# A change to a kernel

A Trainium2 kernel in raw Bass. Each change is traced through the code before it is run; then its result is given, and at the end why.

## The inputs

From the reference program:

~~~python
D_MODEL = 2048
BATCH = 1
SEQ = 256
DEPTH = 2
N_META = 16
CONF_W = 1024
CONF_K = 31
SC_W = 1024
SC_K = 3
AB_SIZES = (CONF_W, CONF_W, SC_W, SC_W, SC_W)
AB_IN = sum(AB_SIZES)
GLA_HEADS = 4
GLA_DK = 128
GLA_DV = 256
GLA_QK = GLA_HEADS * GLA_DK
GLA_V = GLA_HEADS * GLA_DV
GLA_RANK = 16
GLA_GATE_NORM = 16.0
GLA_CHUNK = 64
GLA_SIZES = (GLA_QK, GLA_QK, GLA_V, GLA_V, GLA_RANK)
RW_HEADS = 16
RW_N = 64
RW_W = RW_HEADS * RW_N
RW_DECAY_RANK = 64
RW_A_RANK = 64
RW_G_RANK = 128
RW_SIZES = (RW_W, RW_W, RW_W, RW_DECAY_RANK, RW_A_RANK, RW_G_RANK)
GLA_COLS = sum(GLA_SIZES)
RW_COLS = sum(RW_SIZES)
CD_IN = GLA_COLS + RW_COLS
RW_GN_EPS = 64e-5
D_FF = 5632
FFN_K = 3
EPS = 1e-6
LN_EPS = 1e-5
N_EVEN = (DEPTH + 1) // 2
N_ODD = DEPTH // 2
_first_inputs = first_inputs
_narrow_inputs = first_inputs
DEPTH_2 = 1
BRANCH_WIDTH = 1024
N_BRANCH = 3
A_HEADS = 8
A_KEY = 128
A_VAL = BRANCH_WIDTH // A_HEADS
A_FDIM = A_HEADS * A_KEY
A_CHUNK = 64
B_HEADS = 8
B_CONV = 4
def setup_inputs(seed=0):
    out = dict(first_inputs(seed))
    for name, value in second_inputs(seed + 1).items():
        if name != "x":
            out[name + "_2"] = value
    return out
def setup_inputs(seed=0):
    import zlib
    import numpy as np
    out = dict(_drawn_inputs(seed))
    spreads = {}
    factors = {'ssd_d_2': 64.0}
    for name, (base, spread) in spreads.items():
        noise = np.random.default_rng([zlib.crc32(name.encode()), seed]).standard_normal(out[name].shape)
        drawn = base * np.exp(spread * noise) if base else spread * noise
        out[name] = jnp.asarray(drawn.astype(out[name].dtype))
    for name, factor in factors.items():
        out[name] = (out[name] * factor).astype(out[name].dtype)
    return out
~~~

## The kernel

This version passes the check below. Parts that the changes do not touch are left out, as marked.

~~~python
import numpy as np
import concourse.bass as bass
from concourse import mybir
F32 = mybir.dt.float32
F32R = mybir.dt.float32r
I32 = mybir.dt.int32
ALU = mybir.AluOpType
ACT = mybir.ActivationFunctionType
P = 128
D = 2048
DK = D // P
META, SEQ = 16, 256
T = META + SEQ
TILES = [(0, META), (META, P), (META + P, P)]
CW = 1024 // P
# ... lines 16 to 41 left out
TWO = dict(dt=0, xbc=1, cz=13, f=21, q=29, i=37, bx=45, az=53, bz=61, mix=69)
# ... lines 43 to 71 left out
        view = ap.rearrange("(k p) n -> p k n", p=P)[:, 0:kt, :]
# ... lines 73 to 130 left out
def build(nc, a, out):
# ... lines 132 to 174 left out
    side, _ = place("side", [P, 2048])
    eps_ones, _ = place("eps_ones", [P, P])
    at[0] = (at[0] + 703) // 1024 * 1024 + 320
    arena, arena_off = place("arena", [P, 20480])
# ... lines 179 to 183 left out
    def view(buf, first, *shape):
        n = 1
        for s in shape:
            n *= s
        v = buf[:, first:first + n]
        if len(shape) == 1:
            return v
        names = "abcd"[:len(shape)]
        return v.rearrange(f"p ({' '.join(names)}) -> p {' '.join(names)}", **dict(zip(names, shape)))
# ... lines 193 to 215 left out
    side_in = sem("side_in")
# ... lines 217 to 364 left out
    SQ_AT = {"ab_out": 18768, "down01": 17072, "cd_out": 6416, "down11": X0_AT + 2 * DK * SEQ, "out": 15400}
    sq_tile = {name: view(arena, first, 2, T) for name, first in SQ_AT.items()}
    sq_sum = {name: arena[:, first + 2 * T:first + 3 * T] for name, first in SQ_AT.items()}
    gain_tile, gain_sum = view(side, 1024, 2, T), side[:, 1024 + 2 * T:1024 + 3 * T]
    sq_made, sq_used, sq_summed = sem("sq_made"), [sem(f"sq_used{b}") for b in range(2)], sem("sq_summed")
    BEHIND = {"ab_out": 0, "down01": 1, "cd_out": 2, "down11": 3, "out": 4}
    def square_tile(act, name, i, u, per, c0):
        act.wait_ge(sq_used[u % 2], i * (per // 2) + (BEHIND[name] * (DK // 2) + u // 2 + 1))
        nc.scalar.activation(sq_tile[name][:, u % 2, c0:T], tile_of(h, u, i, per)[:, c0:T], ACT.Square).then_inc(sq_made, 1)
    def sum_squares(pool, name, c0):
        pool.wait_ge(norm_sum, (1, 2, 3, 4, 6)[BEHIND[name]])
        total, squares = sq_sum[name], sq_tile[name]
        nc.gpsimd.memset(total, 0.0)
        with pool.Fori(0, DK // 2) as i:
            for b in range(2):
                pool.drain()
                pool.wait_ge(sq_made, i * 2 + (BEHIND[name] * DK + b + 1))
                nc.gpsimd.tensor_tensor(total[:, c0:T], total[:, c0:T], squares[:, b, c0:T], ALU.add).then_inc(sq_used[b], 1)
        pool.drain().then_inc(sq_summed, 1)
    def two_squares(act, i, u):
        act.wait_ge(sq_used[u % 2], i + (BEHIND["down11"] * (DK // 2) + 1))
        x = tile_of(h, u, i, 2)[:, META:T]
        nc.scalar.activation(sq_tile["down11"][:, u % 2, META:T], x, ACT.Square)
        nc.scalar.activation(x, x, ACT.Copy, scale=col("norm_final", i * 2 + u))
        act.drain()
        nc.scalar.activation(tile_of(x0_hi, u, i, 2), x, ACT.Copy, scale=col("norm_w_2", i * 2 + u)).then_inc(x0_hi_made, 1)
        nc.scalar.activation(gain_tile[:, u % 2, META:T], x, ACT.Square).then_inc(sq_made, 1)
    def sum_two(pool):
        pool.wait_ge(norm_sum, 4)
        total, squares = sq_sum["down11"], sq_tile["down11"]
        nc.gpsimd.memset(total, 0.0)
        nc.gpsimd.memset(gain_sum, 0.0)
        with pool.Fori(0, DK // 2) as i:
            for b in range(2):
                pool.drain()
                pool.wait_ge(sq_made, i * 2 + (BEHIND["down11"] * DK + b + 1))
                nc.gpsimd.tensor_tensor(total[:, META:T], total[:, META:T], squares[:, b, META:T], ALU.add)
                nc.gpsimd.tensor_tensor(gain_sum[:, META:T], gain_sum[:, META:T], gain_tile[:, b, META:T], ALU.add).then_inc(sq_used[b], 1)
        pool.drain().then_inc(sq_summed, 1)
    def two_roots_tensor(pe):
        pe.wait_ge(sq_summed, BEHIND["down11"] + 1)
        total = sq_sum["down11"][:, META:T]
        nc.tensor.matmul(ps[:, 2, 0:SEQ], ones[:], gain_sum[:, META:T], start=True, stop=False)
        nc.tensor.matmul(ps[:, 2, 0:SEQ], eps_ones[:], total, start=False, stop=True).then_inc(norm_sum, 1)
        nc.tensor.matmul(ps[:, 3, 0:SEQ], ones[:], total, start=True, stop=True).then_inc(norm_sum, 1)
    def two_roots_scalar(act):
        nc.scalar.activation(eps[:, 12:13], eps[:, 3:4], ACT.Abs_reciprocal_sqrt)
        for n in range(2):
            act.wait_ge(norm_sum, 5 + n)
            nc.scalar.activation(roots[:, n], ps[:, 2 + n, 0:SEQ], ACT.Abs_reciprocal_sqrt, bias=eps[:, (4, 0)[n]:(4, 0)[n] + 1],
                                 scale=1.0 / D).then_inc(norm_std, 1)
    def two_norm_pool(pool):
        pool.wait_ge(norm_std, 5)
        for k in range(DK):
            mm = nc.gpsimd.tensor_tensor(x2_in[:, k], h[:, k, META:T], roots[:, 0], ALU.mult)
            if k % 4 == 3:
# ... lines 421 to 427 stand in the diff
            pe.wait_ge(sq_summed, BEHIND[behind] + 1)
            nc.tensor.matmul(ps[:, 2, 0:w], ones[:], sq_sum[behind][:, c0:T], start=True, stop=True).then_inc(norm_sum, 1)
            return
        for g in range(4):
            pe.wait_ge(norm_sq[n], g + 1)
            for k in range(4 * g, 4 * g + 4):
                mm = nc.tensor.matmul(ps[:, 2, 0:w], ones[:], xn[:, k, 0:w], start=(k == 0), stop=(k == DK - 1))
        mm.then_inc(norm_sum, 1)
    def norm_scalar(act, n, c0, split_out, behind=None, after=None, hi=x_hi):
        w = T - c0
        for g in range(4) if behind is None else ():
            t = slice(4 * g, 4 * g + 4)
            if after is not None:
                act.wait_ge(norm_xn, 4 * after + g + 1)
            nc.scalar.activation(xn[:, t, 0:w], h[:, t, c0:T], ACT.Square).then_inc(norm_sq[n], 1)
        nc.scalar.activation(eps[:, 8 + n:9 + n], eps[:, 3:4], ACT.Abs_reciprocal_sqrt)
        act.wait_ge(norm_sum, n + 1)
        nc.scalar.activation(ps[:, 3, 0:w], ps[:, 2, 0:w], ACT.Abs_reciprocal_sqrt, bias=eps[:, 0:1], scale=1.0 / D).then_inc(norm_std, 1)
        for g in range(4) if split_out else ():
            t = slice(4 * g, 4 * g + 4)
            act.wait_ge(norm_xn, 2 * n + g + 1)
            nc.scalar.activation(hi[:, t, 0:w], xn[:, t, 0:w], ACT.Copy).then_inc(norm_hi[n], 1)
    def norm_vector(dve, n, c0, gain, to=None, hi=x_hi, lo=x_lo):
        w = T - c0
        def low(g):
            t = slice(4 * g, 4 * g + 4)
            dve.wait_ge(norm_hi[n], g + 1)
            nc.vector.tensor_tensor(lo[:, t, 0:w], xn[:, t, 0:w], hi[:, t, 0:w].bitcast(F32), ALU.subtract).then_inc(norm_lo[n], 1)
        dve.wait_ge(norm_std, n + 1)
        for g in range(4):
            for k in range(4 * g, 4 * g + 4):
                mm = nc.vector.scalar_tensor_tensor(out=xn[:, k, 0:w] if to is None else to(k), in0=h[:, k, c0:T],
                                                    scalar=gain(k), in1=ps[:, 3, 0:w], op0=ALU.mult, op1=ALU.mult)
            mm.then_inc(norm_xn, 1)
            if to is None and g:
                low(g - 1)
        if to is None:
            dve.drain()
            low(3)
    FT0 = 2 * FH * HID_W[0]
    f_gate, f_val = view(arena, FT0, 2, T), view(arena, FT0 + 2 * T, 2, T)
    f_act, f_hid = view(arena, FT0 + 4 * T, 2, T), view(arena, FT0 + 6 * T, 2, T)
    f_raw, f_root = view(arena, FT0 + 8 * T, 2, T), arena[:, FT0 + 10 * T:FT0 + 11 * T]
    hid_tapped = sem("hid_tapped")
    def input_high(act, layer, t):
        c = TAIL * layer
        nc.scalar.activation(x_hi[:, t, 0:T - c], h[:, t, c:T], ACT.Copy, scale=col("norm_ffn", DK * layer + t)).then_inc(norm_hi[2 * layer + 1], 1)
    def input_low(dve, layer, t):
        c = TAIL * layer
        dve.wait_ge(norm_hi[2 * layer + 1], t + 1)
        nc.vector.scalar_tensor_tensor(out=x_lo[:, t, 0:T - c], in0=h[:, t, c:T], scalar=col("norm_ffn", DK * layer + t),
                                       in1=x_hi[:, t, 0:T - c].bitcast(F32), op0=ALU.mult, op1=ALU.subtract).then_inc(norm_lo[2 * layer + 1], 1)
    def root_scalar(act, layer):
        w = T - TAIL * layer
        nc.scalar.activation(eps[:, 9 + 2 * layer:10 + 2 * layer], eps[:, 3:4], ACT.Abs_reciprocal_sqrt)
        act.wait_ge(norm_sum, 2 * layer + 2)
# ... lines 484 to 515 left out
    def ffn_vector(dve, layer, f):
# ... lines 517 to 550 left out
        def low_input(i, s):
            dve.wait_ge(x0_hi_made, i * 2 + (s + 1))
            nc.vector.scalar_tensor_tensor(out=tile_of(x0_lo, s, i, 2), in0=tile_of(h, s, i, 2)[:, META:T],
                                           scalar=col("norm_w_2", i * 2 + s), in1=tile_of(x0_hi, s, i, 2).bitcast(F32),
                                           op0=ALU.mult, op1=ALU.subtract).then_inc(x0_lo_made, 1)
        def add(i, u):
            if u == 2 and layer and f:
                low_input(i, 0)
# ... lines 559 to 562 left out
            if u == 3 and layer and f:
                dve.drain()
                low_input(i, 1)
# ... lines 566 to 849 left out
        nc.scalar.activation(g_e, g_e, ACT.Exp, scale=-1.0)
# ... lines 851 to 855 left out
        done(nc.scalar.activation(g_x, g_cum, ACT.Exp, scale=1.0 / GLA_NORM))
        yield 12
        nc.scalar.activation(g_e, g_cum, ACT.Exp, scale=-1.0 / GLA_NORM)
# ... lines 859 to 862 left out
        done(nc.scalar.activation(g_end, g_end, ACT.Exp, scale=1.0 / GLA_NORM))
# ... lines 864 to 881 left out
        done(nc.scalar.activation(g_x, g_x, ACT.Exp, scale=-0.5))
    def gla_tensor(pe):
        done = lambda ins: ins.then_inc(gla_t, 1)
        yield 3
        pe.wait_ge(side_in, 16)
# ... lines 887 to 989 left out
        L, mult, add, sub, n = lanes[lane_n], ALU.mult, ALU.add, ALU.subtract, META
# ... lines 991 to 1065 left out
        L, mult, add, sub, n = lanes[lane_n], ALU.mult, ALU.add, ALU.subtract, P
# ... lines 1067 to 1254 left out
    def edge_tensor(pe, lane_n):
        L, n = lanes[lane_n], META
        X, Y = L.b + 1, L.b + 2
        for q in range(PAIRS_RW // 2):
# ... lines 1259 to 1266 left out
            else:
                pe.wait_ge(gla_s, GLA_S["rstd"])
                pe.wait_ge(rws_s, RWS_S["low"])
                pe.wait_ge(side_in, 64)
# ... lines 1271 to 1274 left out
            nc.tensor.matmul(ps[:, X, 0:T], side[0:64, c], z_low[0:64], start=True, stop=True)
            done(nc.tensor.matmul(ps[:, Y, 0:T], side[64:128, c], z_low[64:128], start=True, stop=True))
# ... lines 1277 to 1330 left out
    def body_tensor(pe, lane_n):
        L, n = lanes[lane_n], P
        B = L.b
        for q in range(PAIRS_RW // 2):
# ... lines 1335 to 1469 left out
            done(nc.tensor.matmul(ps[:, B, 0:CD_W], side[:, 1024 + p * P:1024 + (p + 1) * P], z_g[:, TAIL:], start=True, stop=True))
# ... lines 1471 to 1560 left out
                nc.vector.tensor_tensor(x, acc[:, 0:CD_W], x, ALU.add).then_inc(free, 1)
                for k in ([t - 2] if name == "y" and t > 1 else []) + ([t - 1, t] if name == "y" and t == DK - 1 else []):
                    input_low(dve, 1, k)
        upto = stream(dve, "mid", split_part, work)
        weave(upto, gla_vector(dve), edge_vector(dve, 0), edge_vector(dve, 1), body_vector(dve, 0), body_vector(dve, 1), cd_vector(dve))
        upto(len(ph["mid"].parts))
    def mid_tensor(pe):
        def operand(u, k):
            name, t = what(u)
            if name in ("o", "y"):
                if t == 0:
                    pe.wait_ge(cd_lo, k // 4 + 1 if name == "o" else k + 3)
                return (buf[:, k, 0:CD_W] for buf in ((xm_hi, xm_lo) if name == "o" else (yc_hi, yc_lo)))
            if u == 0 and k % 4 == 0:
                pe.wait_ge(norm_lo[2], k // 4 + 1)
            return xm_hi[:, k, 0:T], xm_lo[:, k, 0:T]
        upto = stream_tensor(pe, "mid", operand, 1)
        weave(upto, gla_tensor(pe), edge_tensor(pe, 0), edge_tensor(pe, 1), body_tensor(pe, 0), body_tensor(pe, 1))
        upto(len(ph["mid"].parts))
    S2 = SEQ
    TOKT = S2 // P
    HALF = [slice(0, 4), slice(4, 8)]
    SLOT = 2048
    def slot(n, *shape):
        buf, first = (arena, n * SLOT) if n < 10 else (spare, 0)
        return view(buf, first, *(shape or (CW, S2)))
    def log1p_vector(dve, e, s, s2, acc, step=lambda: None):
        nc.vector.tensor_scalar(s, e, 2.0, None, ALU.add)
        dve.drain()
        nc.vector.reciprocal(s, s)
        dve.drain()
        nc.vector.tensor_tensor(s, s, e, ALU.mult)
        dve.drain()
        nc.vector.tensor_tensor(s2, s, s, ALU.mult)
        nc.vector.memset(acc, 2.0 / 17)
        dve.drain()
        for n in range(15, 0, -2):
            step()
            nc.vector.tensor_tensor(acc, acc, s2, ALU.mult)
            dve.drain()
            nc.vector.tensor_scalar(acc, acc, 2.0 / n, None, ALU.add)
            dve.drain()
        nc.vector.tensor_tensor(acc, acc, s, ALU.mult)
        dve.drain()
    def kind(u):
        name = [n for n in TWO if TWO[n] <= u][-1]
        return name, u - TWO[name]
    NX, GROUPS, SH = 12, 2, 16
    PAIRS = CW // GROUPS
    ROUNDS = CW // 2
    c_x, c_z, o_c = view(arena, 4 * SLOT, NX, S2), slot(8), slot(6)
    c_dt, c_e, c_s, c_s2, c_log, c_cum, c_dec = (arena[0:SH, 3 * SLOT + 256 * n:3 * SLOT + 256 * n + 256] for n in range(7))
    c_sel = spare[0:SH, 0:4 * P].rearrange("p (a b) -> p a b", b=P)
    c_l = view(spare, 512, 4, TOKT, P)
    c_cq = view(spare, 1536, 4, P)
    c_btok, c_cb = view(arena, 2 * SLOT, TOKT, P), view(arena, 2 * SLOT + 256, TOKT, P)
    c_xtok, c_xend = view(arena, 2 * SLOT + 512, 2, TOKT, P), view(arena, 2 * SLOT + 1024, 2, P)
    c_state, c_grow = view(arena, 2 * SLOT + 1280, 2, P), view(arena, 2 * SLOT + 1536, 4, P)
    c_tok = view(arena, 3 * SLOT + 1792, 3, TOKT, SH)
    x_raw = view(arena, 2 * SLOT + 1536, 2, S2)
    x_tapped = sem("x_tapped")
    c_sq, c_std = slot(9), view(spare, 0, GROUPS, S2)
    x_tap, x_silu, dt_kept = sem("x_tap"), sem("x_silu"), sem("dt_kept")
    ssd_v, ssd_s, ssd_t = trio("ssd")
    SSD_V = order("summed", "tok", *[f"{st}{n}" for n in range(ROUNDS)
                                     for st in (*(("cb",) if n == 0 else ()), "sel", "turned0_", "turned1_", "xend", "scores0_", "scores1_", "y",
                                                *(("cb",) if n == 1 else ()))], "gated0", "gated1", "o_c")
    SSD_S = order("dt_e", "to_end", *[f"{st}{n}" for n in range(ROUNDS) for st in ("decay0_", "decay1_", "state")], "cz", "squared", "rstd")
    SSD_T = order("tok", *[f"{st}{n}" for n in range(ROUNDS)
                           for st in (*(("cb",) if n == 0 else ()), "turned0_", "turned1_", "state", "mixed", *(("cb",) if n == 1 else ()))], "sums")
    SSD_AT = [20 + 12 * n for n in range(ROUNDS)]
    SSD_END = 20 + 12 * ROUNDS
    NH2 = CW
    h_q, h_b, h_a, h_k, h_v, h_z = slot(0), slot(1), slot(3, NH2 * TOKT, P), slot(4), slot(7), slot(8)
    h_e = [slot(2), slot(5)]
    level_mask = view(side, 0, 8, P)
    HB = 4
    h_vtok, h_ktok = view(arena, 5 * SLOT, HB * TOKT, P), view(arena, 5 * SLOT + 1024, HB, P)
    h_state = view(arena, 5 * SLOT + 1536, HB, P)
    h_o, h_sq, h_rstd = slot(1), slot(3), slot(4)
    hg_v, hg_s, hg_t = trio("hg")
    STEPS = 2 * (1 + len(LEVELS))
    HG_V = order(*[f"{st}{n + 2 * (st == 'd')}" for n in range(STEPS) for st in ("m", "d") if n >= 2 or st == "d"], "ready0", "ready1")
    HG_S = order("k", "log0", "log1", *[f"e{n}" for n in range(2, STEPS + 2)])
    HG_T = order(*[f"x{n}" for n in range(STEPS)])
    HG_READY = (76, 78, 80, 82)
    HG_AT = [86 + 2.3 * n for n in range(STEPS + 1)]
    hh_v, hh_s, hh_t = trio("hh")
    HH_V = order("ktok0", "state0", "ktok1", "state1", "o_a0", "o_a1")
    HH_S = order("vtok0", "out0", "squared0", "rstd0", "silu", "vtok1", "out1", "squared1", "rstd1")
    HH_T = order(*[f"{st}{g}" for g in range(2) for st in ("turned", "states", "mixed", "sums")])
    HH_AT = [HG_AT[STEPS] + 2 + 9 * g for g in range(2)]
    LRU_AT = HH_AT[1] + 9
    def blocks(buf, half, m):
        return buf[:, HALF[half]].rearrange("p a b -> p (a b)").rearrange("p (n j) -> p n j", j=2 * m)
    l_xc, l_r, l_i, l_h, l_z = slot(9), slot(4), slot(1), slot(3), slot(10)
    l_u = slot(5)
    LRU_STEP = [LRU_AT + 6.5 + 1.3 * n for n in range(12)]
    l_lam = view(lam_at, 0, 5, CW)
    wx, wa = view(side, 0, CW, P), view(side, 1024, CW, P)
    lru_v, lru_s, lru_t = trio("lru")
    LRU_V = order("log_a0", "log_a1", "used0", "used1", "o_b")
    LRU_S = order("lambda", "gates0", "gates1", "a0", "a1", "silu")
    LRU_T = order("gates0", "gates1")
    CAT_HI = {n: nc.alloc_sbuf_tensor_at(f"cat_hi{n}", [P, CW, S2], F32R, offset=arena_off + 4 * SLOT * at_) for n, at_ in ((2, 2), (0, 0), (1, 9))}
    CAT_LO = {n: nc.alloc_sbuf_tensor_at(f"cat_lo{n}", [P, CW, S2], F32R, offset=at_) for n, at_ in
              ((2, arena_off + 4 * SLOT * 6), (0, arena_off + 4 * SLOT * 8), (1, x_off + 8 * DK * SEQ))}
    CAT = {2: slot(6), 0: slot(8), 1: slot(10)}
    gate = view(arena, 7 * SLOT, 4, S2)
    cat_hi_made, cat_lo_made, summed = sem("cat_hi_made"), sem("cat_lo_made"), sem("summed")
    def cat_high(act, n):
        for t in HALF:
            nc.scalar.activation(CAT_HI[n][:, t], CAT[n][:, t], ACT.Copy).then_inc(cat_hi_made, 1)
    def cat_low(dve, n):
        for half, t in enumerate(HALF):
            dve.wait_ge(cat_hi_made, 2 * BRANCHES.index(n) + half + 1)
            nc.vector.tensor_tensor(CAT_LO[n][:, t], CAT[n][:, t], CAT_HI[n][:, t].bitcast(F32), ALU.subtract).then_inc(cat_lo_made, 1)
    def gate_scalar(act, u, g):
        result_ready(act, ph["two"], 0, u)
        if g >= 4:
            act.wait_ge(summed, g - 3)
        nc.scalar.activation(gate[:, g % 4], ps[:, bank("two", u), 0:S2], ACT.Tanh, scale=0.5).then_inc(drained[bank("two", u)], 1)
    def branch_vector(dve, u, g):
        x = h[:, MIX[g][1], META:]
        if MIX[g][0] == BRANCHES[0]:
            if g == 0:
                dve.wait_ge(x2_xn, 4)
                dve.wait_ge(norm_std, 6)
            nc.vector.tensor_tensor(x, x, roots[:, 1], ALU.mult)
        result_ready(dve, ph["two"], 0, u)
        result_out(dve, "two", 0, u - 1)
        nc.vector.scalar_tensor_tensor(out=gate[:, g % 4], in0=gate[:, g % 4], scalar=1.0, in1=ps[:, bank("two", u), 0:S2],
                                       op0=ALU.add, op1=ALU.mult).then_inc(drained[bank("two", u)], 1)
        dve.drain()
        nc.vector.scalar_tensor_tensor(out=x, in0=gate[:, g % 4], scalar=0.5, in1=x, op0=ALU.mult, op1=ALU.add).then_inc(summed, 1)
    def two_scalar(act):
        keep = {"cz": c_z, "f": h_b, "q": h_q, "i": h_v, "az": h_z, "bz": l_z}
        def high_input(g):
            act.wait_ge(x2_xn, g + 1)
            for k in range(4 * g, 4 * g + 4):
                mm = nc.scalar.activation(x2_hi[:, k], x2_in[:, k], ACT.Copy, scale=col("norm_w_2", k))
            mm.then_inc(norm_hi[5], 1)
        def silu(n):
            if TWO["xbc"] + n < SWITCH:
                act.wait_ge(x_tapped, n + 1)
            else:
                result_out(act, "two", 0, TWO["xbc"] + n)
            nc.scalar.activation(c_x[:, XBC[n]], c_x[:, XBC[n]], ACT.Silu, bias=col("ssd_conv_b_2", XBC[n])).then_inc(x_silu, 1)
        def work(u):
            name, t = kind(u)
            acc = ps[:, bank("two", u), 0:S2]
            if name == "mix":
                g = t // 2
                if t % 2 == 0:
                    gate_scalar(act, u, g)
                elif MIX[g][0] == BRANCHES[-1]:
# ... lines 1717 to 1724 stand in the diff
                nc.scalar.activation(c_e, c_dt, ACT.Abs, bias=small[:, 0:1])
                nc.scalar.activation(l_lam[:, 0], cols("rglru_lambda_2", CW), ACT.Abs)
                act.drain()
                nc.scalar.activation(c_e, c_e, ACT.Exp, scale=-1.0).then_inc(ssd_s, 1)
                nc.scalar.activation(l_lam[:, 0], l_lam[:, 0], ACT.Exp, scale=-1.0).then_inc(lru_s, 1)
                return
            if u < SWITCH:
                result_out(act, "two", 0, u)
                acc = x_raw[:, u % 2]
            else:
                result_ready(act, ph["two"], 0, u)
            if name == "xbc":
                nc.scalar.activation(c_x[:, XBC[t]], acc, ACT.Copy, scale=col("ssd_conv_w_2", 3 * NX + XBC[t])).then_inc(x_tap, 1)
                if t:
                    silu(t - 1)
            elif name == "bx":
                nc.scalar.activation(l_xc[:, t], acc, ACT.Identity, scale=col("rglru_conv_w_2", 3 * CW + t),
                                     bias=col("rglru_conv_b_2", t)).then_inc(x_tap, 1)
            else:
                if name == "cz" and t == 0:
                    silu(NX - 1)
                nc.scalar.activation(keep[name][:, t], acc, ACT.Copy).then_inc(drained[bank("two", u)], 1)
# ... lines 1747 to 1756 stand in the diff
                nc.scalar.activation(c_grow[:, h2], ps[:, 2 + e].rearrange("p (a b) -> p a b", b=S2)[:, :, P:], ACT.Exp)
                done(nc.scalar.activation(c_l[:, h2], c_l[:, h2], ACT.Exp))
            upto(at + 6)
            act.wait_ge(ssd_t, SSD_T[f"state{n}"])
            done(nc.scalar.activation(c_state, ps[:, 5, 0:S2].rearrange("p (a b) -> p a b", b=P), ACT.Copy))
        upto(SSD_END - 2)
        done(nc.scalar.activation(c_z, c_z, ACT.Silu))
        upto(SSD_END + 1)
        for half, t in enumerate(HALF):
            act.wait_ge(ssd_v, SSD_V[f"gated{half}"])
            mm = nc.scalar.activation(c_sq[:, t], c_x[:, t], ACT.Square)
        done(mm)
        upto(SSD_END + 4)
        act.wait_ge(ssd_t, SSD_T["sums"])
        nc.scalar.activation(c_std, ps[:, 2, :].rearrange("p (a b) -> p a b", b=S2), ACT.Ln, bias=eps[:, 0:1], scale=1.0 / 512)
        act.drain()
        done(nc.scalar.activation(c_std, c_std, ACT.Exp, scale=-0.5))
        done = lambda ins: ins.then_inc(hg_s, 1)
        upto(HG_READY[0])
        act.wait_ge(ssd_v, SSD_V["o_c"])
        for half, t in enumerate(HALF):
            upto(HG_READY[0] + half)
            mm = nc.scalar.activation(h_k[:, t], h_b[:, t], ACT.Sigmoid, scale=-1.0)
        done(mm)
        for half, t in enumerate(HALF):
            upto(HG_READY[1] + half)
            nc.scalar.activation(h_e[0][:, t], h_b[:, t], ACT.Abs)
        act.drain()
        for half, t in enumerate(HALF):
            upto(HG_READY[2] + half)
            nc.scalar.activation(h_e[0][:, t], h_e[0][:, t], ACT.Exp, scale=-1.0)
        act.drain()
        for half, t in enumerate(HALF):
            upto(HG_READY[3] + half)
            done(nc.scalar.activation(h_e[0][:, t], h_e[0][:, t], ACT.Ln, bias=eps[:, 3:4]))
        for n in range(2, STEPS + 2):
            upto(HG_AT[n - 2] + 1)
            act.wait_ge(hg_v, HG_V[f"d{n}"])
            if n < STEPS:
                m, e = LEVELS[n // 2 - 1], blocks(h_e[n // 2 % 2], n % 2, LEVELS[n // 2 - 1])
                nc.scalar.activation(e[:, :, 0:m], e[:, :, 0:m], ACT.Exp, scale=-1.0)
                done(nc.scalar.activation(e[:, :, m:], e[:, :, m:], ACT.Exp))
            else:
                e, b = h_e[0][:, HALF[n % 2]], h_b[:, HALF[n % 2]]
                nc.scalar.activation(e[:, :, 0:P], e[:, :, 0:P], ACT.Exp)
                done(nc.scalar.activation(e[:, :, P:], b[:, :, P:], ACT.Exp))
        done = lambda ins: ins.then_inc(hh_s, 1)
        for g, at in enumerate(HH_AT):
            upto(at + 1)
            act.wait_ge(hh_t, HH_T[f"turned{g}"])
            done(nc.scalar.activation(h_vtok, ps[:, 2:4].rearrange("p a (b c) -> p (a b) c", c=P), ACT.Copy))
            if g == 0:
                act.wait_ge(hg_v, HG_V["ready1"])
                cat_high(act, 2)
            upto(at + 5)
            act.wait_ge(hh_t, HH_T[f"mixed{g}"])
            done(nc.scalar.activation(h_o[:, HALF[g]], ps[:, 6:8].rearrange("p a (b c) -> p (a b) c", c=S2), ACT.Copy))
            act.drain()
            done(nc.scalar.activation(h_sq[:, HALF[g]], h_o[:, HALF[g]], ACT.Square))
            upto(at + 7)
            act.wait_ge(hh_t, HH_T[f"sums{g}"])
            r = h_rstd[:, HALF[g]]
            nc.scalar.activation(r, ps[:, 2:4].rearrange("p a (b c) -> p (a b) c", c=S2), ACT.Ln, bias=eps[:, 0:1], scale=1.0 / P)
            act.drain()
            done(nc.scalar.activation(r, r, ACT.Exp, scale=-0.5))
            if g == 0:
                done(nc.scalar.activation(h_z, h_z, ACT.Silu))
        upto(HH_AT[1] + 11)
        act.wait_ge(hh_v, HH_V["o_a1"])
        cat_high(act, 0)
        done = lambda ins: ins.then_inc(lru_s, 1)
        for half, t in enumerate(HALF):
            upto(LRU_AT + 1 + 3 * half)
            act.wait_ge(lru_t, LRU_T[f"gates{half}"])
            for first, dst, bias in ((2 + 4 * half, l_r, "rglru_ba_2"), (4 - 2 * half, l_i, "rglru_bx_2")):
                for k in range(4):
                    mm = nc.scalar.activation(dst[:, 4 * half + k], ps[:, first + k // 2, (k % 2) * S2:(k % 2 + 1) * S2], ACT.Sigmoid,
                                              bias=col(bias, 4 * half + k))
                if dst is l_r:
                    upto(LRU_AT + 2 + 3 * half)
            done(mm)
        for half, t in enumerate(HALF):
            upto(LRU_STEP[half])
            act.wait_ge(lru_v, LRU_V[f"log_a{half}"])
            nc.scalar.activation(l_i[:, t], l_r[:, t], ACT.Tanh)
        for half, t in enumerate(HALF):
            upto(LRU_STEP[2 + half])
            nc.scalar.activation(l_r[:, t], l_r[:, t], ACT.Exp)
        act.drain()
        for half, t in enumerate(HALF):
            upto(LRU_STEP[4 + half])
            nc.scalar.activation(l_u[:, t], l_i[:, t], ACT.Ln, bias=eps[:, 3:4], scale=-1.0)
        act.drain()
        for half, t in enumerate(HALF):
            upto(LRU_STEP[6 + half])
            nc.scalar.activation(l_u[:, t], l_u[:, t], ACT.Exp, scale=-0.5)
        act.drain()
        for half, t in enumerate(HALF):
            upto(LRU_STEP[8 + half])
            done(nc.scalar.activation(l_i[:, t], l_i[:, t], ACT.Sqrt, scale=-2.0))
        for half, t in enumerate(HALF):
            upto(LRU_STEP[10 + half])
            mm = nc.scalar.activation(l_z[:, t], l_z[:, t], ACT.Silu)
        done(mm)
        upto(LRU_STEP[11] + 2)
        act.wait_ge(lru_v, LRU_V["o_b"])
        cat_high(act, 1)
        upto(len(ph["two"].parts))
    def two_vector(dve):
        taps = {"xbc": (c_x, XBC, "ssd_conv_w_2", NX), "bx": (l_xc, range(CW), "rglru_conv_w_2", CW)}
# ... lines 1867 to 1874 stand in the diff
                nc.vector.tensor_tensor(c_dt, acc[0:SH], roots[0:SH, 0], ALU.mult).then_inc(drained[bank("two", u)], 1)
            if name in taps:
                buf, tiles, weight, n = taps[name]
                dst = buf[:, tiles[t]]
                if u < SWITCH:
                    result_ready(dve, ph["two"], 0, u)
                    nc.vector.tensor_tensor(x_raw[:, u % 2], acc, roots[:, 0], ALU.mult).then_inc(drained[bank("two", u)], 1)
                    acc = x_raw[:, u % 2]
                    dve.drain()
                dve.wait_ge(x_tap, t + 1 + (NX if name == "bx" else 0))
                for back in range(1, CONV_K):
                    mm = nc.vector.scalar_tensor_tensor(out=dst[:, back:], in0=acc[:, 0:S2 - back], scalar=col(weight, (3 - back) * n + tiles[t]),
                                                        in1=dst[:, back:], op0=ALU.mult, op1=ALU.add)
                    if back < CONV_K - 1:
                        dve.drain()
                mm.then_inc(x_tapped if u < SWITCH else drained[bank("two", u)], 1)
            elif name == "mix" and t % 2:
                branch_vector(dve, u, t // 2)
        upto = stream(dve, "two", split_part, work)
        def low_input(g):
            dve.wait_ge(norm_hi[5], g + 1)
            for k in range(4 * g, 4 * g + 4):
                mm = nc.vector.scalar_tensor_tensor(out=x2_lo[:, k], in0=x2_in[:, k], scalar=col("norm_w_2", k), in1=x2_hi[:, k].bitcast(F32),
                                                    op0=ALU.mult, op1=ALU.subtract)
            mm.then_inc(norm_lo[5], 1)
        done = lambda ins: ins.then_inc(ssd_v, 1)
        upto(6)
        dve.wait_ge(ssd_s, SSD_S["dt_e"])
        dve.wait_ge(seg_made, 3)
        moved = [12]
        def step():
            moved[0] += 1
            upto(moved[0] // 2)
        log1p_vector(dve, c_e, c_s, c_s2, c_log, step)
        nc.vector.tensor_scalar(c_dt, c_dt, small[:, 0:1], 0.0, ALU.add, ALU.max)
        dve.drain()
        nc.vector.tensor_tensor(c_dt, c_dt, c_log, ALU.add)
        dve.drain()
        upto(11)
        nc.vector.tensor_scalar(c_s, c_dt, small[:, 2:3], None, ALU.mult)
        dve.drain()
        nc.vector.tensor_tensor_scan(c_cum, seg[0:SH, 0:S2], c_s, 0.0, ALU.mult, ALU.add)
        dve.drain()
        cum = c_cum.rearrange("p (a b) -> p a b", b=P)
        done(nc.vector.tensor_tensor(c_dec.rearrange("p (a b) -> p a b", b=P), cum[:, :, P - 1:].to_broadcast([SH, TOKT, P]), cum, ALU.subtract))
        upto(12)
        dve.wait_ge(lru_s, LRU_S["lambda"])
        log1p_vector(dve, l_lam[:, 0], l_lam[:, 1], l_lam[:, 2], l_lam[:, 3])
        nc.vector.tensor_scalar(l_lam[:, 4], cols("rglru_lambda_2", CW), -1.0, 0.0, ALU.mult, ALU.max)
        dve.drain()
        nc.vector.tensor_tensor(l_lam[:, 3], l_lam[:, 3], l_lam[:, 4], ALU.add)
        dve.drain()
        nc.vector.tensor_scalar(l_lam[:, 3], l_lam[:, 3], -8.0, None, ALU.mult)
        upto(18)
        dve.wait_ge(ssd_t, SSD_T["tok"])
        done(nc.vector.tensor_copy(c_tok, ps[:, 5, 0:3 * TOKT * SH].rearrange("p (a b c) -> p a b c", a=3, b=TOKT)))
        def scores(g):
            dve.wait_ge(ssd_t, SSD_T[f"cb{g}"])
            nc.vector.tensor_copy(c_btok, ps[:, 7, 0:S2].rearrange("p (a b) -> p a b", b=P))
            done(nc.vector.tensor_tensor(c_cb, ps[:, 7, S2:2 * S2].rearrange("p (a b) -> p a b", b=P),
                                         le[:].unsqueeze(1).to_broadcast([P, TOKT, P]), ALU.mult))
        scores(0)
        for n, at in enumerate(SSD_AT):
# ... lines 1938 to 1940 left out
            for e in range(2):
                dve.wait_ge(ssd_t, SSD_T[f"turned{e}_{n}"])
                for hh in range(2):
                    for j in range(TOKT):
                        hd = 2 * tile + 2 * e + hh
                        mm = nc.vector.tensor_scalar(c_l[:, 2 * e + hh, j], ps[:, 2 + e, hh * S2 + j * P:hh * S2 + (j + 1) * P],
                                                     c_tok[:, 0, j, hd:hd + 1], 0.0, ALU.subtract, ALU.min)
                done(mm)
            for e in range(2):
                upto(at + 2 + e)
                for j in range(TOKT):
                    for hh in range(2):
                        c0, hd = e * S2 + j * P + 64 * hh, 2 * tile + 2 * e + hh
# ... lines 1954 to 1970 left out
            for e in range(2):
                mm = nc.vector.scalar_tensor_tensor(out=c_x[:, tile + e], in0=c_x[:, tile + e], scalar=dskip[:, tile + e:tile + e + 1],
                                                    in1=ps[:, 6, e * S2:(e + 1) * S2], op0=ALU.mult, op1=ALU.add)
# ... lines 1974 to 1977 left out
        dve.wait_ge(ssd_s, SSD_S["cz"])
# ... lines 1979 to 1989 left out
        for half, t in enumerate(HALF):
# ... lines 1991 to 1994 left out
            for k in range(t.start, t.stop):
                nc.vector.tensor_tensor_scan(h_b[:, k], seg[:, 0:S2], h_e[0][:, k], 0.0, ALU.mult, ALU.add)
# ... lines 1997 to 2050 left out
        for half, t in enumerate(HALF):
            upto(LRU_AT + 2 + 3 * half)
            dve.wait_ge(lru_s, LRU_S[f"gates{half}"])
            nc.vector.tensor_tensor(l_r[:, t], l_r[:, t], l_lam[:, 3, t].unsqueeze(2).to_broadcast([P, 4, S2]), ALU.mult)
# ... lines 2055 to 2073 left out
    def two_tensor(pe):
        def operand(u, k):
# ... lines 2076 to 2083 left out
            if u < SWITCH:
                return x0_hi[:, k], x0_lo[:, k]
            if u == SWITCH and k % 4 == 0:
                pe.wait_ge(norm_lo[5], k // 4 + 1)
            return x2_hi[:, k, 0:S2], x2_lo[:, k, 0:S2]
# ... lines 2089 to 2099 left out
        def scores(g):
            pe.wait_ge(x_silu, 2 if g == 0 else 8)
            for j in range(TOKT):
                cols_ = slice(j * P, (j + 1) * P)
                nc.tensor.transpose(ps[:, 7, cols_], c_x[:, 8 + g, cols_], ident[:])
                mm = nc.tensor.matmul(ps[:, 7, S2 + j * P:S2 + (j + 1) * P], c_x[:, 8 + g, cols_], c_x[:, 10 + g, cols_], start=True, stop=True)
            done(mm)
        scores(0)
        for n, at in enumerate(SSD_AT):
# ... lines 2109 to 2112 left out
            for e in range(2):
                for hh in range(2):
                    nc.tensor.matmul(ps[:, 2 + e, hh * S2:(hh + 1) * S2], c_sel[:, 2 * e + hh], c_cum, start=True, stop=True)
                for j in range(TOKT):
                    mm = nc.tensor.transpose(ps[:, 4, e * S2 + j * P:e * S2 + (j + 1) * P], c_x[:, tile + e, j * P:(j + 1) * P], ident[:])
# ... lines 2118 to 2127 left out
            for e in range(2):
                for hh in range(2):
                    rows = slice(64 * hh, 64 * hh + 64)
                    for j in range(TOKT):
                        acc = ps[rows, 6, e * S2 + j * P:e * S2 + (j + 1) * P]
# ... lines 2133 to 2142 left out
        for k in range(CW):
            mm = nc.tensor.matmul(ps[:, 2, (k // PAIRS) * S2:(k // PAIRS + 1) * S2], ones[:], c_sq[:, k], start=(k % PAIRS == 0), stop=(k % PAIRS == PAIRS - 1))
# ... lines 2145 to 2159 left out
        for g, at in enumerate(HH_AT):
# ... lines 2161 to 2178 left out
            for b in range(HB):
                k = HB * g + b
                for j in range(TOKT):
                    acc = ps[:, 6 + b // 2, (b % 2) * S2 + j * P:(b % 2) * S2 + (j + 1) * P]
# ... lines 2183 to 2188 left out
            for b in range(HB):
                mm = nc.tensor.matmul(ps[:, 2 + b // 2, (b % 2) * S2:(b % 2 + 1) * S2], ones[:], h_sq[:, HB * g + b], start=True, stop=True)
            done(mm)
        pe.wait_ge(side_in, 96)
        for half, t in enumerate(HALF):
# ... lines 2194 to 2198 left out
            for first, w in ((2 + 4 * half, wa), (4 - 2 * half, wx)):
                for k in range(4):
                    mm = nc.tensor.matmul(ps[:, first + k // 2, (k % 2) * S2:(k % 2 + 1) * S2], w[:, 4 * half + k], l_xc[:, 4 * half + k], start=True, stop=True)
# ... lines 2202 to 2363 left out
            pool.sem_inc(drained[b], 1)
        nc.gpsimd.memset(ident[:], 1.0)
        nc.gpsimd.memset(ones[:], 1.0)
        nc.gpsimd.memset(eps_ones[:], EPS)
        for n, e in enumerate((EPS, LN_EPS, GN_EPS, 1.0, EPS * EPS)):
            nc.gpsimd.memset(eps[:, n:n + 1], e)
        triangle(pool, ident[:], P, 1, 0)
        triangle(pool, ident[:], P, -1, 0)
        pool.drain().then_inc(masks_made, 1)
        for buf in (pair_ones, le, le64):
            nc.gpsimd.memset(buf[:], 1.0)
        nc.gpsimd.memset(rw_mask[:], 1.0)
        nc.gpsimd.memset(up16[:], -1.0)
        nc.gpsimd.memset(low16[:], -1.0)
        nc.gpsimd.memset(low21[:], 1.0)
        triangle(pool, pair_ones[:], 64, 0, 0)
        triangle(pool, le[:], P, 1, 0)
        triangle(pool, le64[:], 64, 1, 0)
        for n in range(4):
            triangle(pool, rw_mask[:, n], RW_CHUNK, 1, 1 - n % 2)
        triangle(pool, up16[:], 16, 1, 1)
        triangle(pool, low16[:], 16, -1, 1)
        triangle(pool, low21[:], 32, 0, 0)
        v = low21[:].rearrange("p (a b) -> p a b", b=32)
        pool.drain()
        nc.gpsimd.affine_select(out=v, in_=v, pattern=[[-32, 4], [0, 32]], compare_op=ALU.is_ge, fill=0.0, base=-16, channel_multiplier=1)
        pool.drain()
        nc.gpsimd.memset(v[:, :, 16:], 0.0)
        pool.drain()
        nc.gpsimd.memset(ab_a[:, :, 0:CONF_K - 1], 0.0)
        nc.gpsimd.memset(ab_s[:, :, 0:SC_K - 1], 0.0)
        scan_starts(pool, [(0, 1, 1), (META, GLA_CHUNK, 4)])
    def mid_pool(pool):
        pool.dma_start(g_w2, a["cd_gla_w2"][0]).then_inc(side_in, 16)
        pool.wait_ge(side_in, 16)
        pool.dma_start(side[0:64, 0:1024], a["cd_rw_w2"][0]).then_inc(side_in, 16)
        pool.dma_start(side[64:128, 0:1024], a["cd_rw_a2"][0]).then_inc(side_in, 16)
        pool.dma_start(side[:, 1024:2048], a["cd_rw_g2"][0]).then_inc(side_in, 16)
        pool.wait_ge(gla_v, GLA_V["summed"])
        scan_starts(pool, [(0, 1, 1), (META, RW_CHUNK, SEQ // RW_CHUNK)])
        pool.wait_ge(lanes[0].bv, PAIRS_RW // 2 * len(BODY_V))
        sum_squares(pool, "cd_out", TAIL)
    def level_pool(pool):
        pool.wait_ge(norm_sum, 4)
        scan_starts(pool, [(0, P, TOKT)])
        nc.gpsimd.memset(level_mask, 1.0)
        triangle(pool, level_mask[:, 0], P, 1, 0)
        triangle(pool, level_mask[:, 0], P, -1, 0)
        for level, m in enumerate(LEVELS, 1):
            triangle(pool, level_mask[:, level], 2 * m, 0, 0)
            v = level_mask[:, level].rearrange("p (a b) -> p a b", b=2 * m)
            pool.drain()
            nc.gpsimd.affine_select(out=v, in_=v, pattern=[[2 * m, P // (2 * m)], [0, 2 * m]], compare_op=ALU.is_ge, fill=0.0,
                                    base=m - 1, channel_multiplier=-1)
            pool.drain()
            nc.gpsimd.memset(v[:, :, 0:m], 0.0)
    def two_pool(pool):
        two_norm_pool(pool)
        pool.dma_start(wa, a["rglru_wa_2"][0].rearrange("h i j -> i h j")).then_inc(side_in, 16)
        pool.wait_ge(ssd_v, SSD_V["o_c"])
        nc.gpsimd.memset(h_a, 0.0).then_inc(zeroed, 1)
        pool.wait_ge(hg_v, HG_V["ready1"])
        pool.dma_start(wx, a["rglru_wx_2"][0].rearrange("h i j -> i h j")).then_inc(side_in, 16)
        pool.wait_ge(hh_t, HH_T["turned1"])
        sum_squares(pool, "out", META)
    block = nc.Block()
    with block:
        @block.sync
        def _(sp):
            for p in ph.values():
                load_phase(sp, p, load_params if p is ph["ab"] else None)
            end_store(sp)
        @block.scalar
        def _(act):
            start_loads(act)
            start_scalar(act)
            ab_scalar(act)
            root_scalar(act, 0)
            for f in range(2):
                ffn_scalar(act, 0, f)
            meet(act, "ffn0")
            norm_scalar(act, 2, 0, True, "down01", hi=xm_hi)
            mid_scalar(act)
            root_scalar(act, 1)
            for f in range(2):
                ffn_scalar(act, 1, f)
            two_scalar(act)
            meet(act, "out")
            norm_scalar(act, 6, META, False, "out")
            end_keep(act, 1)
        @block.vector
        def _(dve):
            start_vector(dve)
            late_vector(dve)
            dve.wait_ge(seg_made, 1)
            ab_vector(dve)
            dve.wait_ge(norm_std, 2)
            for f in range(2):
                ffn_vector(dve, 0, f)
            meet(dve, "ffn0")
            norm_vector(dve, 2, 0, lambda k: col("norm_mix", DK + k), hi=xm_hi, lo=xm_lo)
            mid_vector(dve)
            dve.wait_ge(norm_std, 4)
            for f in range(2):
                ffn_vector(dve, 1, f)
            two_vector(dve)
            meet(dve, "out")
            norm_vector(dve, 6, META, lambda k: col("final_norm_w_2", k), lambda k: xn[:, k, 0:S2])
            end_keep(dve, 0)
        @block.tensor
        def _(pe):
            start_tensor(pe)
            ab_tensor(pe)
            norm_tensor(pe, 1, 0, "ab_out")
            for f in range(2):
                ffn_tensor(pe, 0, f)
            meet(pe, "ffn0")
            norm_tensor(pe, 2, 0, "down01")
            mid_tensor(pe)
# ... lines 2483 to 2513 left out
~~~

## The check

Each version is built for the chip and then run in the instruction-level simulator with its race detector on. The run must end, and the outputs must be finite and agree with the reference within bounds. A version can fail by a data race, a semaphore race, a deadlock, NaN or inf, wrong values, a read of memory that it has not written, or a refusal by the build. The simulator fills memory that was never written with NaN and refuses most reads of bytes that still belong to an earlier tile.

## Change 1, to the kernel above

~~~diff
--- before.py
+++ after.py
@@ -421,7 +421,7 @@
                 mm.then_inc(x2_xn, 1)
     roots = rw_mask[:].rearrange("p (a b) c -> p a (b c)", b=2)
     x2_in = view(arena, 0, DK, SEQ)
-    SWITCH = 6
+    SWITCH = TWO["cz"]
     def norm_tensor(pe, n, c0, behind=None):
         w = T - c0
         if behind is not None:
@@ -1717,8 +1717,8 @@
                     act.wait_ge(summed, g + 1)
                     square_tile(act, "out", 0, MIX[g][1], 2, META)
                 return
-            if 2 <= u < SWITCH:
-                high_input(u - 2)
+            if 6 <= u < 10:
+                high_input(u - 6)
             if name == "dt":
                 two_roots_scalar(act)
                 result_out(act, "two", 0, u)
@@ -1747,10 +1747,13 @@
         upto = stream(act, "two", round_part, work)
         done = lambda ins: ins.then_inc(ssd_s, 1)
         upto(16)
+        act.drain()
         act.wait_ge(ssd_v, SSD_V["summed"])
         done(nc.scalar.activation(c_dec, c_dec, ACT.Exp))
         for n, at in enumerate(SSD_AT):
             upto(at + 2)
+            if n < 1:
+                act.drain()
             for e in range(2):
                 h2 = slice(2 * e, 2 * e + 2)
                 act.wait_ge(ssd_v, SSD_V[f"turned{e}_{n}"])
@@ -1867,8 +1870,8 @@
         def work(u):
             name, t = kind(u)
             acc = ps[:, bank("two", u), 0:S2]
-            for g in {3: (0,), 4: (1,), 5: (2, 3)}.get(u, ()):
-                low_input(g)
+            if 7 <= u < 11:
+                low_input(u - 7)
             if name == "dt":
                 dve.wait_ge(norm_std, 5)
                 result_ready(dve, ph["two"], 0, u)
~~~

### Trace

1. The hunks in order.
 - `SWITCH` goes from 6 to `TWO["cz"]` = 13. Units 6 to 12 (xbc tiles 5 to 11) now multiply `x0_hi`/`x0_lo`, pass through `x_raw[:, u % 2]` and signal `x_tapped`.
 - ACT `high_input(0..3)` moves from units 2..5 to 6..9 (writes `x2_hi`, increments `norm_hi[5]`).
 - Two `act.drain()` are added, one before the `c_dec` Exp and one in SSD round 0 before the `c_grow` writes.
 - DVE `low_input(0..3)` moves from units 3, 4, 5, 5 to 7, 8, 9, 10 (writes `x2_lo`, increments `norm_lo[5]`).

2. Is the arithmetic right for units 6 to 12? `x0_hi` is h times `norm_final` times `norm_w_2`. `x2_in` is `h` (already scaled by `norm_final`) times `roots[:, 0]`, with `norm_w_2` applied in `high_input`. The root is per token, which is the free column of the PSUM result, so it may be applied afterwards: `tensor_tensor(x_raw[:, u % 2], acc, roots[:, 0], ALU.mult)`. `h` receives `roots[:, 1]` only at the mix units, from 69. The values agree.

3. One xbc unit by hand, u = 6 (t = 5).
 - DVE takes `result_ready`, writes `x_raw[:, 0]`, increments `drained`, drains, and waits `x_tap >= 6`.
 - ACT takes `result_out(act, "two", 0, 6)`, reads `x_raw[:, 0]`, writes `c_x[:, XBC[5]]` and makes `x_tap` 6.
 - DVE then runs three taps with drains between them; the third increments `x_tapped` to 6.
 - ACT calls `silu(4)`, where 1 + 4 < 13 selects `x_tapped >= 5`.
 Each side needs only a first part of the other, so no circle forms. DVE reads one PSUM operand and one SBUF operand, as the engine allows. `drained` still gains one per unit.

4. Can `x_raw[:, 0]` be overwritten at u = 8 while unit 6 reads it? ACT's read of unit 6 increments `x_tap` to 6, which DVE awaited before its taps of unit 6. DVE's own taps precede unit 7's `dve.drain()`. For u = 12 the slot is 0, last used at u = 10, and the same chain holds with `x_tap >= 10`.

5. The end of the range: at u = 13, cz t = 0 calls `silu(11)`. TWO["xbc"] + 11 = 12 < 13, so it waits `x_tapped >= 12`. Units 1 to 12 give exactly twelve increments. At bx, `u < SWITCH` is false, and `x_tap` continues from NX = 12 as coded.

6. `x_raw` is at arena 2*2048 + 1536 = 5632 to 6143, the very bytes of `c_grow`. With the range ending at 12, does the first `c_grow` write collide? It comes after `upto(22)` on ACT. `silu(11)`, earlier on ACT, waited for unit 12's last tap; the taps before that one were drained, so DVE's reads are over. ACT's own read of unit 12 is closed by the added drains. `c_xtok`, `c_xend` and `c_state` end at 5632, and `c_dt` starts at 6144, so neither touches `x_raw`.

7. `x0` must now live through unit 12. `X0_AT` is not printed. `sq_tile["down11"]` starts at `X0_AT + 8192` and with `sq_sum["down11"]` behind it takes 816 columns of a 20480 arena, so `X0_AT` is at most 11472. The earlier version read x0 through unit 5 while writing `x_raw` (5632), `c_dt` (6144) and several `c_x` tiles. Since `scores(0)` needs tiles 8 and 10 after only two silus, tile 10 (10752 to 11007) was among them. An 8192-column x0 therefore starts at 11008 or later. `c_x` ends at 8192 + 3072 = 11264. Only tile 11 could meet x0, and only if the start lay in 11008 to 11263; the line is unseen and nothing printed shows this.

8. Who else writes above 11264 before unit 12 is multiplied? `c_z` is slot 8, 16384 to 18431, and is probably inside x0. Its first write is ACT at u = 13, after `result_ready(act, ph["two"], 0, 13)`. The Trainium skill's TensorE page states that matmuls start and complete in program order, so all of unit 12's reads are over. `o_c`, `c_sq`, `gate` and the h buffers there come later still. DVE's SSD work in this window uses slots 2 and 3, `spare` and `l_lam`. This closes on unit 13's result.

9. `x2_in`, arena 0 to 4095, is now read through DVE unit 10. Slots 0 and 1 are first rewritten at f (unit 21, `h_b`) and q (unit 29). ACT reaches unit 21 after PE's unit 21, which is after unit 13, and that waited for `norm_lo[5]` up to 4, the count after `low_input(3)`. Ordered. Each `low_input(g)` increments on its fourth instruction; the lo reads of a group are on one queue, and the increment belongs to the last.

10. Which waits went with the moved blocks? DVE used to reach unit 5's end with `norm_hi[5] >= 4`, hence with Pool past `x2_xn` 4. Does later code lean on that? The SSD start waits `seg_made` 3 and `dt_e` itself, `branch_vector` waits `x2_xn` 4 itself, and `c_dt` waits `norm_std` 5. Pool computes only `x2_in` meanwhile, its load of `wa` goes to `side`, and nobody else touches slots 0 and 1. Nothing printed depended on the old place.

11. Deadlock? PE at `u == SWITCH` = 13 waits `norm_lo[5]` 1..4, from DVE units 7..10, which need `norm_hi[5]` 1..4 from ACT units 6..9, which need `x2_xn` from Pool after `norm_std` 5 (ACT unit 0). None needs unit 13.
 ACT `upto(16)` needs DVE unit 12. DVE goes `upto(6)`, then log1p steps running `upto(13 // 2)` = 6 up to `upto(10)`, then 11, `summed`, 12, the lambda wait (set in ACT unit 0), then `upto(18)`, all before waiting `tok`. ACT's `summed` wait comes after `upto(16)` and is met before DVE's `upto(12)`. No loop appears; how `stream` weaves weight parts is left out.

12. Do DVE units inside `log1p_vector` disturb it? `step()` sits between a drained add and the next multiply; the units touch `x_raw`, `c_x` and `x2_lo`, not `c_s2` or `c_log`. Safe.

13. The added drains need no semaphore and block nothing. `x2_hi`/`x2_lo` were written while x0 was being read in the earlier version, so they are disjoint from x0; writing them later meets no printed rival before unit 13.

14. Weighing: no fault was found. The riskiest new access is `c_grow` over `x_raw`, closed by `silu(11)` waiting for `x_tapped` 12 plus the ACT drain. Next is `c_z` over x0, closed by `result_ready` of unit 13. The remaining doubt is the unseen `X0_AT` and stream code. The forecast is that the version passes.

Verdict before the run: it passes the check (chance of passing: 87 in 100).

### Result

The version failed with a data race.

~~~text
RaceCondition: Single-core race (core 0)
WRITE(arena_82) without proper synchronization with prior op READ(arena_82) which is DVE instruction #2847, but this WRITE is only synchronized with DVE instructions through #2846.
Prior Instruction I-10229 : DVE TensorScalarPtr wait:S[x_tap]>=10 out=[dt.float32@arena_82_set+9473:[[20480, 128], [1, 255]]] in=[dt.float32@arena_82_set+5632:[[20480, 128], [1, 255]], dt.float32@vec_62_set+1131:[[1170, 128], [1, 1]], dt.float32@arena_82_set+9473:[[20480, 128], [1, 255]]] op0=AluOpType.mult reverse0=False op1=AluOpType.add reverse1=False apply_transpose=False is_tensor_scalar_addr=False is_scalar_tensor_tensor=True is_tensor_tensor_scan=False negate_second_output=False 
Current Instruction I-5393 : ACT Activation wait:S[ssd_vector]>=5 out=[dt.float32@arena_82_set+5632:[[20480, 128], [1, 256]]] in=[dt.float32@ps_set+1152:[[4096, 128], [256, 2], [1, 128]], 0, 1, 0] func=ActivationFunctionType.Exp 
~~~

## Trying a fix

The message sets the ACT Exp into arena columns 5632 to 5887, `c_grow[:, 0:2]` of round 0 (`ssd_vector>=5` is `turned0_0`), against DVE #2847. That is the first tap of unit 10: `x_tap>=10` means t = 9, and it reads `x_raw[:, 0]` at 5632. ACT is ordered only through #2846. Step 6 took `silu(11)` to come before `upto(22)` ends. The numbers fit a stream position worth likely half a unit, so ACT has only passed unit 10, whose `result_out` covers DVE's write of `x_raw` but not its taps. `SWITCH = TWO["cz"]` set it off: unit 11 would also overwrite a live `c_grow`. A wait would leave that overwrite, so `x_raw` needs other bytes. `SQ_AT["down11"]` offers 544 dead columns for its 512.

~~~diff
--- before.py
+++ after.py
@@ -1618,5 +1618,5 @@
     c_state, c_grow = view(arena, 2 * SLOT + 1280, 2, P), view(arena, 2 * SLOT + 1536, 4, P)
     c_tok = view(arena, 3 * SLOT + 1792, 3, TOKT, SH)
-    x_raw = view(arena, 2 * SLOT + 1536, 2, S2)
+    x_raw = view(arena, SQ_AT["down11"], 2, S2)
     x_tapped = sem("x_tapped")
     c_sq, c_std = slot(9), view(spare, 0, GROUPS, S2)
~~~

`c_grow` no longer shares bytes with `x_raw`. The old squares are dead by unit 1: DVE waits `norm_std` 5, which follows `norm_sum` 5, `sq_summed` and Pool's drain; `sq_sum` lies beyond 512 columns. The next printed user is likely `c_sq` in slot 9, after `x_tapped` 12. Risks are the unseen `X0_AT` against tile 11 of `c_x`, and a circle of ACT and DVE at units 11 and 12 inside round 0. Both look less likely than a pass. Chance of passing: 80 in 100.

The patched version passed the check.

The run confirms that the race ends once `x_raw` leaves the bytes of `c_grow`; it was not run on a chip. This cures the fault and gives up none of the longer x0 range. The half unit per stream position, the value of `X0_AT` and `c_sq` as next user rest on left-out lines. The two added `act.drain()` stay; neither orders DVE's taps, and `c_grow` no longer needs them.

## Why change 1 failed

The deciding rule is the Trainium skill's overview: engines run in parallel and synchronize only through semaphores. With `SWITCH = 6`, `x_raw` ended at unit 5, and `silu(4)` at unit 6 waited for its last tap long before `c_grow` was written. A run of the failing version on the chip can give wrong values.

The trace in hindsight. Step 6 chose the right buffers and closed them wrongly. It assumed that `upto(22)` means unit 22.

Printed lines contradict that. `upto(len(ph["two"].parts))` counts parts. If parts were units, ACT's `upto(HH_AT[0] + 1)`, beyond 88, would include the gate of u = 77 (g = 4), which waits `summed` 1. By the printed names (the operand lines are left out), that likely needs a mix product of `CAT_HI[2]`, yet ACT's first `cat_high` comes only after this `upto`. ACT would wait on itself, so units must lag the numbers.

`scores(1)`, which waits for only 8 of the 12 `x_silu` counts, also suggests that SSD rounds start while xbc tiles are still arriving.

Step 11's "ACT `upto(16)` needs DVE unit 12" falls with the same assumption. So, likely, does step 6's "ACT's own read of unit 12 is closed by the added drains", since the drains come before ACT reaches unit 12. Step 14 then named the `c_grow` reuse as closed by `silu(11)`, which ACT had not yet reached.

To carry over. When a change lengthens the life of a scratch buffer that shares bytes with a later stage's buffer, establish in which units the progress calls count before placing that stage after the last use. A drain on the writing engine does not order another engine's reads.
